# Reordering of the interleaved product jobs in the mixer, the matching weight sums on GpSimd, and a TensorE program whose next layer is emitted inside the expert branch

A Trainium2 kernel in raw Bass, reviewed for correctness before it was run.

## The reference

~~~python
import jax, jax.numpy as jnp
from jax import lax
import numpy as np
D_MODEL = 1024
BATCH = 1
SEQ = 256
DEPTH = 2
MEM_LEN = 256
MIX_WIDTH = D_MODEL
HG_WIDTH = MIX_WIDTH // 2
HG_HEADS = 4
HG_DK = HG_WIDTH // HG_HEADS
HG_DV = HG_WIDTH // HG_HEADS
HG_CHUNK = 64
ATT_WIDTH = MIX_WIDTH - HG_WIDTH
ATT_HEADS = 8
ATT_DH = ATT_WIDTH // ATT_HEADS
DILATED_PATTERNS = ((128, 1), (512, 4), (2048, 16))
ROPE_THETA = 10000.0
X_HEADS = 4
X_DH = D_MODEL // X_HEADS
N_GROUPS = 4
EXPERTS_PER_GROUP = 4
N_EXPERTS = N_GROUPS * EXPERTS_PER_GROUP
TOP_K_IN_GROUP = 2
EXPERT_FF = 512
NORM_EPS = 1e-6
IN_PROJ_WIDTH = 4 * HG_WIDTH + 3 * ATT_WIDTH
IN_SPLITS = (HG_WIDTH, 2 * HG_WIDTH, 3 * HG_WIDTH, 4 * HG_WIDTH,
             4 * HG_WIDTH + ATT_WIDTH, 4 * HG_WIDTH + 2 * ATT_WIDTH)
kernel_name = 'hybrid_hgrn2_dilated_attn_hmoe'
F32 = jnp.float32
def rms_norm(x, g):
    xf = x.astype(F32)
    y = xf * lax.rsqrt(jnp.mean(xf * xf, axis=-1, keepdims=True) + NORM_EPS)
    return (y * g.astype(F32)).astype(x.dtype)
def rope(t, positions):
    dh = t.shape[-1]
    inv = ROPE_THETA ** (-jnp.arange(0, dh, 2, dtype=F32) / dh)
    ang = positions.astype(F32)[:, None, :, None] * inv
    cos, sin = jnp.cos(ang), jnp.sin(ang)
    t1, t2 = jnp.split(t, 2, axis=-1)
    return jnp.concatenate([t1 * cos - t2 * sin, t2 * cos + t1 * sin], axis=-1)
def chunked_gated_recurrence(q, k, v, logf):
    B, H, S, dk = q.shape
    dv = v.shape[-1]
    nc = S // HG_CHUNK
    def chunks(t):
        return t.reshape(B, H, nc, HG_CHUNK, t.shape[-1]).transpose(2, 0, 1, 3, 4)
    causal = jnp.tril(jnp.ones((HG_CHUNK, HG_CHUNK), dtype=bool))
    def step(state, xs):
        qc, kc, vc, gc = xs
        b = jnp.cumsum(gc, axis=-2)
        diff = b[:, :, :, None, :] - b[:, :, None, :, :]
        decay = jnp.exp(jnp.where(causal[:, :, None], diff, -jnp.inf))
        scores = jnp.einsum('bhtk,bhsk,bhtsk->bhts', qc, kc, decay)
        o = (jnp.einsum('bhts,bhsv->bhtv', scores, vc)
             + jnp.einsum('bhtk,bhkv->bhtv', qc * jnp.exp(b), state))
        b_last = b[:, :, -1:, :]
        state = (jnp.exp(b_last)[:, :, 0, :, None] * state
                 + jnp.einsum('bhsk,bhsv->bhkv', kc * jnp.exp(b_last - b), vc))
        return state, o
    state0 = jnp.zeros((B, H, dk, dv), F32)
    _, outs = lax.scan(step, state0, (chunks(q), chunks(k), chunks(v), chunks(logf)))
    return outs.transpose(1, 2, 0, 3, 4).reshape(B, H, S, dv)
def hgrn2_mixer(q, f_logit, i, g, lb, out_gain):
    B, S, _ = q.shape
    def heads(t):
        return t.reshape(B, S, HG_HEADS, -1).transpose(0, 2, 1, 3).astype(F32)
    qh, zf, ih = heads(q), heads(f_logit), heads(i)
    lbh = lb.astype(F32).reshape(HG_HEADS, 1, HG_DK)
    f = lbh + (1.0 - lbh) * jax.nn.sigmoid(zf)
    o = chunked_gated_recurrence(qh, 1.0 - f, ih, jnp.log(f))
    o = o * lax.rsqrt(jnp.mean(o * o, axis=-1, keepdims=True) + NORM_EPS)
    o = o * out_gain.astype(F32).reshape(HG_HEADS, 1, HG_DV)
    o = o.transpose(0, 2, 1, 3).reshape(B, S, HG_WIDTH)
    return (o * jax.nn.silu(g.astype(F32))).astype(q.dtype)
def dilated_branch(q, k, v, dilation, n_back):
    B, H, S, dh = q.shape
    L = S // dilation
    blk = n_back
    nb = -(-L // blk)
    pad = nb * blk - L
    def to_blocks(t):
        t = t.reshape(B, H, L, dilation, dh).transpose(0, 1, 3, 2, 4)
        t = jnp.pad(t, ((0, 0), (0, 0), (0, 0), (0, pad), (0, 0)))
        return t.reshape(B, H, dilation, nb, blk, dh)
    def with_prev(t):
        prev = jnp.pad(t, ((0, 0), (0, 0), (0, 0), (1, 0), (0, 0), (0, 0)))[:, :, :, :-1]
        return jnp.concatenate([prev, t], axis=-2)
    qb = to_blocks(q)
    kk, vv = with_prev(to_blocks(k)), with_prev(to_blocks(v))
    s = jnp.einsum('bhrnqd,bhrnkd->bhrnqk', qb, kk)
    qi = jnp.arange(blk)[:, None]
    kj = jnp.arange(2 * blk)[None, :]
    dist = qi + blk - kj
    band = (dist >= 0) & (dist <= n_back)
    valid = band[None] & ((jnp.arange(nb)[:, None, None] > 0) | (kj[None] >= blk))
    s = jnp.where(valid, s, -jnp.inf)
    m = jnp.max(s, axis=-1)
    p = jnp.exp(s - m[..., None])
    den = jnp.sum(p, axis=-1)
    o = jnp.einsum('bhrnqk,bhrnkd->bhrnqd', p, vv) / den[..., None]
    def from_blocks(t):
        c = t.shape[-1]
        t = t.reshape(B, H, dilation, nb * blk, c)[:, :, :, :L]
        return t.transpose(0, 1, 3, 2, 4).reshape(B, H, S, c)
    return from_blocks(o), from_blocks(m[..., None])[..., 0], from_blocks(den[..., None])[..., 0]
def dilated_attention_mixer(q, k, v, positions):
    B, S, _ = q.shape
    def heads(t):
        return t.reshape(B, S, ATT_HEADS, ATT_DH).transpose(0, 2, 1, 3).astype(F32)
    qh = rope(heads(q), positions) * (ATT_DH ** -0.5)
    kh = rope(heads(k), positions)
    vh = heads(v)
    outs, ms, dens = [], [], []
    for window, dilation in DILATED_PATTERNS:
        o, m, d = dilated_branch(qh, kh, vh, dilation, window // dilation)
        outs.append(o)
        ms.append(m)
        dens.append(d)
    outs, ms, dens = jnp.stack(outs), jnp.stack(ms), jnp.stack(dens)
    wts = dens * jnp.exp(ms - jnp.max(ms, axis=0, keepdims=True))
    wts = wts / jnp.sum(wts, axis=0, keepdims=True)
    o = jnp.sum(wts[..., None] * outs, axis=0)
    return o.transpose(0, 2, 1, 3).reshape(B, S, ATT_WIDTH).astype(q.dtype)
def memory_cross_attention(h, mem_n, wq, wkv, wo):
    B, S, D = h.shape
    q = (h @ wq).reshape(B, S, X_HEADS, X_DH)
    k, v = jnp.split(mem_n @ wkv, 2, axis=-1)
    k = k.reshape(B, MEM_LEN, X_HEADS, X_DH)
    v = v.reshape(B, MEM_LEN, X_HEADS, X_DH)
    s = jnp.einsum('bshd,bmhd->bhsm', q, k).astype(F32) * (X_DH ** -0.5)
    p = jax.nn.softmax(s, axis=-1)
    o = jnp.einsum('bhsm,bmhd->bshd', p, v.astype(F32)).reshape(B, S, D)
    return o.astype(h.dtype) @ wo
def hierarchical_moe(h, w_rg, w_re, w_gate, w_up, w_down):
    B, S, D = h.shape
    t = h.reshape(-1, D)
    g_logits = (t @ w_rg).astype(F32)
    g_prob = jax.nn.softmax(g_logits, axis=-1)
    g_sel = jnp.argmax(g_logits, axis=-1)
    g_onehot = jax.nn.one_hot(g_sel, N_GROUPS, dtype=F32)
    g_w = jnp.sum(g_prob * g_onehot, axis=-1, keepdims=True)
    e_logits = (t @ w_re).astype(F32).reshape(-1, N_GROUPS, EXPERTS_PER_GROUP)
    e_in = jnp.einsum('nge,ng->ne', e_logits, g_onehot)
    top_v, top_i = lax.top_k(e_in, TOP_K_IN_GROUP)
    e_w = jax.nn.softmax(top_v, axis=-1) * g_w
    ids = g_sel[:, None] * EXPERTS_PER_GROUP + top_i
    gates = jnp.einsum('nk,nke->ne', e_w, jax.nn.one_hot(ids, N_EXPERTS, dtype=F32))
    hg = jnp.einsum('nd,edf->nef', t, w_gate)
    hu = jnp.einsum('nd,edf->nef', t, w_up)
    act = (jax.nn.silu(hg.astype(F32)) * hu.astype(F32) * gates[..., None]).astype(t.dtype)
    y = jnp.einsum('nef,efd->nd', act, w_down)
    return y.reshape(B, S, D).astype(h.dtype)
def setup_inputs(seed: int = 0) -> dict:
    key = jax.random.key(seed)
    ks = jax.random.split(key, 24)
    def w(k, shape, fan_in):
        return jax.random.normal(k, shape, F32) * (fan_in ** -0.5)
    def gain(k, shape):
        return 1.0 + 0.02 * jax.random.normal(k, shape, F32)
    return {
        'x': jax.random.normal(ks[0], (BATCH, SEQ, D_MODEL), F32),
        'mem': jax.random.normal(ks[1], (BATCH, MEM_LEN, D_MODEL), F32),
        'positions': (jnp.arange(SEQ, dtype=jnp.int32)[None, :]
                      + jax.random.randint(ks[2], (BATCH, 1), 0, 4096, dtype=jnp.int32)),
        'norm_mix': gain(ks[3], (DEPTH, D_MODEL)),
        'w_in': w(ks[4], (DEPTH, D_MODEL, IN_PROJ_WIDTH), D_MODEL),
        'hg_lower_bounds': 1.0 + 0.1 * jax.random.normal(ks[5], (DEPTH, HG_WIDTH), F32),
        'hg_out_norm': gain(ks[6], (DEPTH, HG_WIDTH)),
        'w_out': w(ks[7], (DEPTH, MIX_WIDTH, D_MODEL), MIX_WIDTH),
        'norm_cross': gain(ks[8], (DEPTH, D_MODEL)),
        'norm_mem': gain(ks[9], (DEPTH, D_MODEL)),
        'wq_x': w(ks[10], (DEPTH, D_MODEL, D_MODEL), D_MODEL),
        'wkv_x': w(ks[11], (DEPTH, D_MODEL, 2 * D_MODEL), D_MODEL),
        'wo_x': w(ks[12], (DEPTH, D_MODEL, D_MODEL), D_MODEL),
        'norm_ffn': gain(ks[13], (DEPTH, D_MODEL)),
        'w_router_group': w(ks[14], (DEPTH, D_MODEL, N_GROUPS), D_MODEL),
        'w_router_expert': w(ks[15], (DEPTH, D_MODEL, N_EXPERTS), D_MODEL),
        'w_gate': w(ks[16], (DEPTH, N_EXPERTS, D_MODEL, EXPERT_FF), D_MODEL),
        'w_up': w(ks[17], (DEPTH, N_EXPERTS, D_MODEL, EXPERT_FF), D_MODEL),
        'w_down': w(ks[18], (DEPTH, N_EXPERTS, EXPERT_FF, D_MODEL), EXPERT_FF),
        'norm_final': gain(ks[19], (D_MODEL,)),
    }
def reference(x, mem, positions, norm_mix, w_in, hg_lower_bounds, hg_out_norm, w_out,
              norm_cross, norm_mem, wq_x, wkv_x, wo_x, norm_ffn, w_router_group,
              w_router_expert, w_gate, w_up, w_down, norm_final):
    lb_sm = jax.nn.softmax(hg_lower_bounds.astype(F32), axis=0)
    lbs = jnp.cumsum(lb_sm, axis=0) - lb_sm[0:1]
    for l in range(DEPTH):
        h = rms_norm(x, norm_mix[l])
        proj = h @ w_in[l]
        hq, hf, hi, hgate, aq, ak, av = jnp.split(proj, IN_SPLITS, axis=-1)
        y_hg = hgrn2_mixer(hq, hf, hi, hgate, lbs[l], hg_out_norm[l])
        y_att = dilated_attention_mixer(aq, ak, av, positions)
        x = x + jnp.concatenate([y_hg, y_att], axis=-1) @ w_out[l]
        x = x + memory_cross_attention(rms_norm(x, norm_cross[l]), rms_norm(mem, norm_mem[l]),
                                       wq_x[l], wkv_x[l], wo_x[l])
        x = x + hierarchical_moe(rms_norm(x, norm_ffn[l]), w_router_group[l], w_router_expert[l],
                                 w_gate[l], w_up[l], w_down[l])
    return rms_norm(x, norm_final)
_drawn_inputs = setup_inputs
def setup_inputs(seed=0):
    import zlib
    import numpy as np
    out = dict(_drawn_inputs(seed))
    spreads = {}
    factors = {'norm_cross': 4.041, 'norm_mem': 3.051, 'norm_final': 2.844}
    for name, (base, spread) in spreads.items():
        noise = np.random.default_rng([zlib.crc32(name.encode()), seed]).standard_normal(out[name].shape)
        drawn = base * np.exp(spread * noise) if base else spread * noise
        out[name] = __import__('jax').numpy.asarray(drawn.astype(out[name].dtype))
    for name, factor in factors.items():
        out[name] = (out[name] * factor).astype(out[name].dtype)
    return out
~~~

## The kernel before

This version passed the check below.

Parts that the change does not touch are left out, as marked.

~~~python
import math
from contextlib import ExitStack
import numpy as np
import concourse.bass as bass
from concourse import mybir
P = 128
ALU = mybir.AluOpType
ACT = mybir.ActivationFunctionType
F32 = mybir.dt.float32
I32 = mybir.dt.int32
BF16 = mybir.dt.bfloat16
AX = mybir.AxisListType.X
D = 1024
C = D // P
T = 256
M = T // P
DEPTH = 2
HG_HEADS = 4
ATT_HEADS = 8
DH = 64
X_HEADS = 4
X_DH = D // X_HEADS
N_GROUPS = 4
N_EXPERTS = 16
FF = 512
W = 512
NEG = -1.0e30
EPS = 1e-6
ROPE_THETA = 10000.0
SLOTS = 6
LATE, KEYS, WORK = SLOTS, SLOTS + 1, SLOTS + 2
LAST_SLOTS = {0: LATE, 5: KEYS, 6: WORK}
UNITS = ["k0", "k1", "v0", "v1", "hf", "hq", "hi", "av", "hg", "aq", "ak", "o0", "o1", "q0", "q1", "p0", "p1"]
SUMS = "sums"
KV_UNITS = 4
PAIRS = N_EXPERTS // 2
TURNS = [("qT", 0), ("kT", 1), ("kT", 0), ("qT", 1)]
FIRST_SEVENTHS = [("m1", "A"), ("m2", "D")]
BETWEEN = [[("m6", "D"), ("m5", "D")], [("m7", "D"), ("m3", "D")], [("hg0", "D")], [("hg1", "D")], [("m4", "D"), ("n1", "A")],
           [("n2", "D"), ("n6", "D")], [("n5", "D"), ("n7", "D")], [("n3", "D"), ("n4", "D")]]
def job_list():
    quarters = [(m, c) for m in range(M) for c in range(2)]
    jobs = [(f"t1_{m}{c}", "D") for m, c in quarters]
    jobs += [(f"{name}{k}", "A") for name in ("hf", "hq") for k in range(2)]
    jobs += FIRST_SEVENTHS
    for j, some in enumerate(BETWEEN):
        jobs += some + [(f"lev{j}_{m}", "D") for m in range(M)]
    jobs += [(f"{name}{m}", "A") for name, m in TURNS]
    jobs += [("cross", "D")]
    jobs += [(f"hp{m}", "D") for m in range(M)]
    jobs += [("s0", "D"), ("s1", "D"), ("s2", "D"), ("t2_0", "A"), ("s3", "D"), ("s4", "D"), ("t2_1", "A"), ("s5", "D")]
    jobs += [(f"et{k}", "DA"[k % 2]) for k in range(6)]
    jobs += [("ap0", "D"), ("ap1", "A")]
    jobs += [(f"wo{n}{m}", "D") for m in range(M) for n in range(2)]
    jobs += [(f"t3_{m}{c}", "D") for m, c in quarters]
    jobs += [(f"qx{k}", "A") for k in range(4)]
    jobs += [(f"sx{g}{m}", "A") for g in range(2) for m in range(M)]
    jobs += [(f"pt0{jb}", "D") for jb in range(2)] + [("px0", "D"), ("px1", "A")]
# ... lines 59 to 62 left out
JOBS = job_list()
NAMES = [n for n, _ in JOBS]
NJ = len(JOBS)
EMPTIER = dict(JOBS)
NTH = {n: sum(w == EMPTIER[n] for _, w in JOBS[:i + 1]) for i, (n, _) in enumerate(JOBS)}
EMPTIED = {w: sum(x == w for _, x in JOBS) for w in "AD"}
FIRST_ROWS = (0, 1)
OPENED_AT = {"wo00": "et0", "wo10": "et0", "wo01": "et2", "wo11": "et2", "ox00": "px2", "ox10": "ox00", "ox01": "ox00", "ox11": "ox00"}
def bank_plan(more):
# ... lines 72 to 75 left out
    for name in NAMES + more:
# ... lines 77 to 79 left out
        if name in more:
            free.sort(key=lambda bank: bank[0] in FIRST_ROWS)
        if name not in begun:
            begin(name)
        free.append((bank_of[name], name))
    return bank_of, before
BANK, BANK_BEFORE = bank_plan(["router_kv0", "router_kv1"])
LAST_USE = {"hf": "hf1", "hq": "hq1", "hi": "m4", "av": "m3", SUMS: "n4", "aq": "n4", "ak": "n3", "hg": "hg1",
            "o0": "wo01", "o1": "wo11", "q0": "qx1", "q1": "qx3", "p0": "ox01", "p1": "ox11"}
def unit_places():
    order = []
    for layer in range(DEPTH):
# ... lines 92 to 95 left out
        n = SLOTS + len(more)
        order += [(layer, (j // 6, j % 6), more.get(j % n)) for j in range(6 * PAIRS)]
    places, at, tenants = {}, 0, {}
    for layer, key, slot in order:
# ... lines 100 to 105 left out
PLACES = unit_places()
SCORES = [(0, (0, 2, 4, 6)), (0, (1, 3, 5, 7)), (1, (0, 2)), (1, (1, 3)), (1, (4, 6)), (1, (5, 7))]
ROUTER_KV = 2
LOOP_KV = 7
OUT_BANK = ((4, 7), (5, 6))
CAP = 64
DENSE_JOBS = 20
DENSE_LINKS = 12
ROUTED_LINKS = 4
def out_order(p):
    return [(n, m) for n in range(2) for m in range(M)] if p + 1 < PAIRS else [(n, m) for m in range(M) for n in range(2)]
def routed_counts():
    done = {(0, "first0"): 1, (0, "first1"): 2}
    for p in range(PAIRS):
        more = p + 1 < PAIRS
        for name in ("gate", "up", "weights", "rows0" if more else None, "act", "rows1" if more else None,
                     "down0", "down1") + tuple(f"out{n}{m}" for n, m in out_order(p)):
# ... lines 123 to 125 left out
ROUTED = routed_counts()
# ... lines 127 to 133 left out
def trunk(nc, x_in, mem_in, pos_in, inv_in, gains_in, og_in, w_mix, w_router, w_experts, nf_in, out):
    ctx = ExitStack()
    with ctx:
        def sb(name, shape, dt=F32):
            return ctx.enter_context(nc.sbuf_tensor(name, shape, dt))
        def sem(name):
            return ctx.enter_context(nc.semaphore(name))
# ... lines 141 to 152 left out
        S = late[:, 2 * M * W:3 * M * W].rearrange("p (m a t) -> p m a t", m=M, a=HG_HEADS)
        PT = sb("PT", [P, 3, ATT_HEADS, P])
# ... lines 155 to 174 left out
        Q = work[:, 0, :].rearrange("p (a t) -> p a t", a=HG_HEADS)
        K = work[:, 1, :].rearrange("p (a t) -> p a t", a=HG_HEADS)
        F = work[:, 2, :].rearrange("p (a t) -> p a t", a=HG_HEADS)
        TOT = work[:, 3, :].rearrange("p (a t) -> p a t", a=HG_HEADS)
        E = work[:, :, :].rearrange("p a b -> p (a b)")
# ... lines 180 to 199 left out
        banks = [ctx.enter_context(nc.psum_tensor(f"bank{i}", [P, W], F32)) for i in range(8)]
# ... lines 201 to 282 left out
        def wait_free(eng, L, key):
# ... lines 284 to 289 left out
            if isinstance(old, tuple):
                eng.wait_ge(slots_read, 3 * PAIRS * l + 3 * old[0] + old[1] // 2 + 1)
            elif old in UNITS[:KV_UNITS]:
                eng.wait_ge(kv_done, 2 * UNITS.index(old) + 2)
# ... lines 294 to 319 left out
        HALF_PI = float(np.pi / 2)
# ... lines 321 to 339 left out
        by_slot = nc.dram_tensor("by_slot", (N_EXPERTS * CAP, D), F32, kind="Internal").ap()
# ... lines 341 to 355 left out
        one1 = wsm[:, 184:216].rearrange("p (m n) -> p m n", m=M)
        def either_way(eng, L, routed, dense, routed_first=None, routed_last=None, dense_first=None, dense_last=None):
            eng.wait_ge(flag_done, L + 1)
            fullest = eng.value_load(most[0:1, 0:1], min_val=0, max_val=T)
            with eng.If(fullest > CAP):
# ... lines 361 to 366 left out
            with eng.Else():
                if routed_first:
                    routed_first()
                for p in range(PAIRS):
                    routed(p)
                if routed_last:
                    routed_last()
        block = ctx.enter_context(nc.Block())
        @block.sync
        def _(sp):
# ... lines 377 to 382 left out
            for L in range(DEPTH):
                for u, name in enumerate(UNITS):
# ... lines 385 to 390 left out
                    load(slot, w_mix[L, u, :, :])
                for p in range(PAIRS):
                    for s in range(6):
                        wait_free(sp, L, (p, s))
# ... lines 395 to 397 left out
        def _(pe):
# ... lines 399 to 416 left out
            def project(L, name, lhs, m, w):
# ... lines 418 to 420 left out
                close(last)
            def project_T(L, name, rhs, w, n2, halves=()):
                b = open_bank(L, name)
                for k in range(2):
                    for c in range(C):
                        if halves and k == 0 and c % 4 == 0:
                            wait_emptied(pe, L, halves[c // 4])
                        last = nc.tensor.matmul(b[:, k * T:(k + 1) * T], w[:, c, (n2 + k) * P:(n2 + k + 1) * P],
                                                rhs[:, c, :], start=(c == 0), stop=(c == C - 1))
                close(last)
# ... lines 431 to 440 left out
                            last = nc.tensor.matmul(b[:, k * T:(k + 1) * T], w[:, c, n:n + P], memory[:, c, :], start=(c == 0), stop=(c == C - 1))
                        else:
                            last = nc.tensor.matmul(b[:, :], memory[:, c, (j % 2) * P:(j % 2 + 1) * P], w[:, c, :], start=(c == 0), stop=(c == C - 1))
                if chunks[-1] == C - 1:
                    last.then_inc(kv_done, 1)
            def next_kv(j, b, chunks=range(C)):
                pe.wait_ge(kv_loaded, 16 * (j // 2 + 1))
                kv_job(j, b, kv_unit, memT, chunks)
            pe.wait_ge(ident_done, 2)
            memrow = E[:, 0:M * D].rearrange("p (m d) -> p m d", m=M)
            for m in range(M):
                pe.wait_ge(mem_scaled, m + 1)
                for c2 in range(2):
                    b = banks[4 + 2 * m + c2]
                    for k, s in enumerate(by_columns(memrow, m, c2)):
                        last = nc.tensor.transpose(b[:, k * P:(k + 1) * P], s, ident[:, :])
                    last.then_inc(mem_tr, 1)
            pe.wait_ge(mem_gained, 4)
            for L in range(DEPTH):
                if L == 0:
                    for j in range(8):
                        if j == 4:
                            pe.wait_ge(mem_kept, 4)
                        kv_job(j, banks[j], unit(UNITS[j // 2]), hT, parts=lambda half: wait_loaded(pe, L, UNITS[j // 2], half))
                def last_values(chunks):
                    if L:
                        kv_job(7, banks[0], kv_unit, memT, chunks)
                if L:
                    pe.wait_ge(kv_loaded, 64)
                last_values(range(5))
                for m in range(M):
                    pe.wait_ge(normed, 6 * L + m + 1)
                    for c2 in range(2):
                        transposes(L, f"t1_{m}{c2}", by_columns(xs, m, c2))
                    last_values(range(5, 6) if m == 0 else range(6, C))
                for name in ("hf", "hq"):
                    wait_unit(L, name)
                    for k in range(2):
                        project_T(L, f"{name}{k}", hT, unit(name, L), 2 * k, ("t1_10", "t1_11") if (name, k) == ("hf", 0) else ())
                def rows_by(name):
                    wait_unit(L, name[:2])
                    project(L, name, hT, int(name[2]), unit(name[:2], L))
                def seventh(name):
                    one, two, late_sums = ("hi", "av", 4) if name[0] == "m" else ("aq", "ak", 11)
                    t = 0 if name[0] == "m" else 4
                    rows_at, sums_at, weights, weights_at = {
                        "1": (rows_block(0, 0), 0, weight_block(L, one, 0), 0), "2": (rows_block(0, 1), 0, weight_block(L, one, 1), 0),
                        "5": (token_sums(0), 1, weight_block(L, SUMS, 0), t + 1), "6": (token_sums(1), 2, weight_block(L, SUMS, 1), t + 2),
                        "7": (token_sums(2), 3, weight_block(L, two, 0), t + 3), "3": (token_sums(3), 4, weight_block(L, two, 1), 0),
# ... lines 490 to 496 left out
                    if weights_at:
                        pe.wait_ge(weight_sum, 11 * L + weights_at)
                    b = open_bank(L, name)
                    for c in range(4):
                        last = nc.tensor.matmul(b[:, :], rows_at[:, c, :], weights[:, c, :], start=(c == 0), stop=(c == 3))
                    close(last)
                for name, _ in FIRST_SEVENTHS:
                    seventh(name)
                for j, some in enumerate(BETWEEN):
                    for name, _ in some:
                        if name[0] in "mn":
# ... lines 508 to 533 left out
                wait_emptied(pe, L, "lev7_1")
                wait_emptied(pe, L, "m4")
                for m in range(M):
                    if m:
# ... lines 538 to 597 left out
                for m in range(M):
# ... lines 599 to 601 left out
                    for k in (range(2), range(2, 6))[m]:
                        shares_T(k)
                wait_emptied(pe, L, "m3")
                for g in range(2):
                    wait_emptied(pe, L, f"et{4 * g}")
# ... lines 607 to 675 left out
                NR = N_GROUPS + N_EXPERTS
# ... lines 677 to 712 left out
                NE = N_EXPERTS
# ... lines 714 to 720 left out
                def fill(p, s, half=None):
                    for i in range(2) if half is None else (half,):
                        wait_loaded(pe, L, (p, s), i)
                def expert_unit(p, s):
                    return slot_view(PLACES[L, (p, s)][0])
                def routed_job(last):
                    last.then_inc(r_jobs[L], 1)
                def gate_up(p):
                    pe.wait_ge(r_rowsT[L], 2 * p + 2)
                    for g in range(2):
                        for c in range(C):
                            for b2 in range(2):
                                if c % 4 == 0:
                                    fill(p, 2 * g + b2, c // 4)
                                w = expert_unit(p, 2 * g + b2)[:, c * W:(c + 1) * W]
                                last = nc.tensor.matmul(banks[2 + g][b2 * CAP:(b2 + 1) * CAP, :], rows_T_of(p)[:, c, b2 * CAP:(b2 + 1) * CAP],
                                                        w, start=(c == 0), stop=(c == C - 1))
                        routed_job(last)
                fullest = None
                if L + 1 == DEPTH:
                    pe.wait_ge(flag_done, L + 1)
                    fullest = pe.value_load(most[0:1, 0:1], min_val=0, max_val=T)
                pe.wait_ge(r_hot[L], 1)
                for c2 in range(2):
                    for k in range(4):
                        for m in range(M):
                            cols = xs[:, m, (4 * c2 + k) * P:(4 * c2 + k + 1) * P]
                            last = nc.tensor.matmul(banks[FIRST_ROWS[c2]][:, k * P:(k + 1) * P], cols, hot[:, m, :], start=(m == 0), stop=(m == M - 1))
                    routed_job(last)
                router_kv(1, range(3, C))
                if L + 1 < DEPTH:
                    pe.wait_ge(kv_emptied, 8 + ROUTER_KV)
                gate_up(0)
                def rows_transposes(p, c2):
                    if c2 == 0:
                        pe.wait_ge(r_loaded[L][p % 2], 16 * ((p + 1) // 2))
                        if L + 1 < DEPTH:
                            pe.wait_ge(kv_emptied, 8 + min(p - 2 + ROUTER_KV, LOOP_KV - 1) + 1 if p > 1 else 8 + ROUTER_KV)
                    for k in range(4):
                        last = nc.tensor.transpose(banks[c2][:, k * P:(k + 1) * P], rows[p % 2][:, (4 * c2 + k) * P:(4 * c2 + k + 1) * P], ident[:, :])
                    routed_job(last)
                def routed(p):
                    if p:
                        gate_up(p)
                    pe.wait_ge(r_hot[L], p + 2)
                    if p:
                        pe.wait_ge(r_added[L], 4 + 4 * p)
                    for m in range(M):
                        last = nc.tensor.transpose(banks[7][:, m * P:(m + 1) * P], gated[:, m, :], ident[:, :])
                    routed_job(last)
                    if p + 1 < PAIRS:
                        rows_transposes(p + 1, 0)
                    pe.wait_ge(r_act[L], p + 1)
                    for k in range(4):
                        last = nc.tensor.transpose(banks[4][:, k * P:(k + 1) * P], ract_of[L][:, k * P:(k + 1) * P], ident[:, :])
                    routed_job(last)
                    if p + 1 < PAIRS:
                        rows_transposes(p + 1, 1)
                    pe.wait_ge(r_evac[L], 4 * p + 2)
                    for n in range(2):
                        for c in range(4):
                            for b2 in range(2):
                                if n == 0 and c % 2 == 0:
                                    fill(p, 4 + b2, c // 2)
                                w = expert_unit(p, 4 + b2)[:, c * D + n * W:c * D + (n + 1) * W]
                                last = nc.tensor.matmul(banks[5 + n][b2 * CAP:(b2 + 1) * CAP, :], ractT_of[L][:, c, b2 * CAP:(b2 + 1) * CAP],
                                                        w, start=(c == 0), stop=(c == 3))
                        routed_job(last)
# ... lines 789 to 792 left out
                    if L + 1 < DEPTH and ROUTER_KV + p < LOOP_KV:
                        pe.wait_ge(r_rowsT[L], 2 * p + 4)
                        next_kv(ROUTER_KV + p, banks[0])
                def dense(p):
                    n4 = 4 * p + 4
                    for b2 in range(2):
                        for s in (b2, 2 + b2):
                            fill(p, s)
                            w = expert_unit(p, s).rearrange("p (c n) -> p c n", c=C)
                            for m in range(M):
                                if s < 2:
                                    pe.wait_ge(d_act[L], n4 + 2 * b2)
                                for c in range(C):
                                    last = nc.tensor.matmul(banks[(0 if s < 2 else 2) + m][:, :], hT[:, c, m * P:(m + 1) * P],
                                                            w[:, c, :], start=(c == 0), stop=(c == C - 1))
                                last.then_inc(d_jobs[L], 1)
                        for m in range(M):
                            pe.wait_ge(d_act[L], n4 + 2 * b2 + m + 1)
                            pe.wait_ge(d_actT[L], n4 + 2 * b2 + m)
                            for k in range(4):
                                last = nc.tensor.transpose(banks[4][:, k * P:(k + 1) * P], actb_of[L][:, m, k * P:(k + 1) * P], ident[:, :])
                            last.then_inc(d_jobs[L], 1)
                            pe.wait_ge(d_actT[L], n4 + 2 * b2 + m + 1)
                            if m == 0:
                                fill(p, 4 + b2)
                            w = expert_unit(p, 4 + b2).rearrange("p (c n) -> p c n", c=4)
                            for n in range(2):
                                pe.wait_ge(d_added[L], 2 * n4 + 4 * b2 + 2 * m)
                                for c in range(4):
                                    last = nc.tensor.matmul(banks[5 + n][:, :], actT_of[L][:, c, :], w[:, c, n * W:(n + 1) * W],
                                                            start=(c == 0), stop=(c == 3))
                                last.then_inc(d_jobs[L], 1)
                def routed_banks():
                    pe.wait_ge(r_added[L], 4 * PAIRS + 4)
                def dense_start():
                    if L + 1 < DEPTH:
                        pe.wait_ge(kv_emptied, 8 + ROUTER_KV)
                def dense_banks():
                    pe.wait_ge(d_added[L], 8 * PAIRS + 8)
                    if L + 1 < DEPTH:
                        for j in range(ROUTER_KV, LOOP_KV):
                            next_kv(j, banks[j])
                if L + 1 < DEPTH:
                    either_way(pe, L, routed, dense, None, routed_banks, dense_start, dense_banks)
                else:
                    with pe.If(fullest <= CAP):
                        for p in range(PAIRS):
                            routed(p)
                    with pe.Else():
                        for p in range(PAIRS):
                            dense(p)
        @block.scalar
        def _(act):
            for l in range(DEPTH):
                act.sem_inc(d_actT[l], 4)
            act.dma_start(gains[:, :, 0:36], gains_in).then_inc(gains_loaded, 16)
            act.wait_ge(zeroed, 1)
            nc.scalar.activation(sm[:, 108:109], sm[:, 109:110], ACT.Square)
            for m in range(M):
                act.wait_ge(mem_loaded[m], 16)
                nc.scalar.activation(sq, E[:, m * D:(m + 1) * D], ACT.Square, accum_out=mss[:, m:m + 1]).then_inc(mem_sq, 1)
                act.wait_ge(mem_sq, m + 1)
            for m in range(M):
                for c2 in range(2):
                    act.wait_ge(mem_gained, 2 * m + c2 + 1)
                    nc.scalar.activation(memT[:, 4 * c2:4 * c2 + 4, m * P:(m + 1) * P],
                                         banks[4 + 2 * m + c2][:, :].rearrange("p (c t) -> p c t", c=4), ACT.Copy).then_inc(mem_kept, 1)
            with nc.allow_non_contiguous_dma(reason="small vectors, once"):
                act.dma_start(early[:, 0:M].bitcast(I32), pos_in.rearrange("(m p) -> p m", p=P)).then_inc(angles_loaded, 16)
                act.dma_start(early[:, 64:96], inv_in.partition_broadcast(P)).then_inc(angles_loaded, 16)
            act.wait_ge(lb_max, 1)
            nc.scalar.activation(gains[:, :, 36:40], gains[:, :, 36:40], ACT.Exp).then_inc(lb_exp, 1)
            act.wait_ge(zeroed, 2)
            act.dma_start(by_slot.rearrange("(g p) d -> p g d", p=P), S[:, :, :, :].rearrange("p m a t -> p (m a t)").unsqueeze(1).to_broadcast([P, PAIRS, D]))\
               .then_inc(rows_zeroed, 16)
            act.wait_ge(trig_arg, 1)
# ... lines 869 to 884 left out
            for L in range(DEPTH):
                act.wait_ge(y_done, 2 * L)
                with nc.allow_non_contiguous_dma(reason="one row to all partitions"):
                    act.dma_start(og[:, :], og_in[L:L + 1, :].rearrange("l n -> (l n)").partition_broadcast(P)).then_inc(og_loaded, 16)
                def empty(name, dst, func=ACT.Copy, scale=1.0, view=None):
# ... lines 890 to 922 left out
                for m in range(M):
                    wait_job(act, L, f"hg{m}")
                    nc.scalar.activation(gg[:, m, :], bank(f"hg{m}")[:, :], ACT.Exp, scale=-1.0).then_inc(gate_exp, 1)
                wait_job(act, L, "n1")
                nc.scalar.activation(turned(0, 1), bank("n1")[:, :], ACT.Copy)
                empty("n1", turned(0, 0))
                for name, m in TURNS:
                    w = ("qT", "kT").index(name)
# ... lines 931 to 983 left out
                def first_loads():
                    act.wait_ge(r_sent[L], 16 * 2 * M)
                    for p in (1, 2):
                        load_rows(p)
                def routed(p):
                    act.wait_ge(r_jobs[L], ROUTED[p, "gate"])
                    nc.scalar.activation(rexp_of[L], banks[2][:, :], ACT.Exp, scale=-1.0).then_inc(r_gexp[L], 1)
# ... lines 991 to 1000 left out
                    if L + 1 < DEPTH and ROUTER_KV + p < LOOP_KV:
                        next_kv(ROUTER_KV + p, banks[0])
                def dense(p):
                    n4 = 4 * p + 4
                    for b2 in range(2):
                        for m in range(M):
                            act.wait_ge(d_jobs[L], DENSE_JOBS * p + 10 * b2 + m + 1)
                            act.wait_ge(d_act[L], n4 + 2 * b2)
                            nc.scalar.activation(gexp_of[L][:, m, :], banks[m][:, :], ACT.Exp, scale=-1.0).then_inc(d_gexp[L], 1)
                        for m in range(M):
# ... lines 1011 to 1013 left out
                def dense_last():
                    if L + 1 < DEPTH:
                        for j in range(ROUTER_KV, LOOP_KV):
                            next_kv(j, banks[j])
                either_way(act, L, routed, dense, first_loads, None, None, dense_last)
            squares_of_sums(DEPTH - 1)
            for m in range(M):
# ... lines 1021 to 1025 left out
        def _(pool):
# ... lines 1027 to 1056 left out
            for L in range(DEPTH):
# ... lines 1058 to 1064 left out
                if L:
                    pool.wait_ge(kv_done, 8 * L + 8)
                    nc.gpsimd.memset(S[:, :, :, :], 0.0).then_inc(late_reset, 1)
                def weight_sums(ins):
                    ins.then_inc(weight_sum, 1)
                minus = nc.gpsimd.tensor_tensor
                b11, b21, b12, b22 = (weight_block(L, name, k) for name in ("hi", "av") for k in range(2))
                t1, t2 = weight_block(L, SUMS, 0), weight_block(L, SUMS, 1)
                for half in range(2):
                    wait_loaded(pool, L, "hi", half)
                    wait_loaded(pool, L, "av", half)
                wait_free(pool, L, SUMS)
                weight_sums(minus(t1, b12, b11, ALU.subtract))
                pool.wait_ge(weight_sum, 11 * L + 1)
                weight_sums(minus(t2, b22, t1, ALU.subtract))
                pool.wait_ge(weight_sum, 11 * L + 2)
                weight_sums(minus(b12, b22, b12, ALU.subtract))
                pool.wait_ge(weight_sum, 11 * L + 3)
                tot_n = 0
                pool.wait_ge(f_done, 2 * L + 2)
                for prev, cu in zip([F] + tots, tots):
                    pv = prev.rearrange("p a (b u) -> p a b u", u=2)
                    nc.gpsimd.tensor_tensor(cu, pv[:, :, :, 0], pv[:, :, :, 1], ALU.mult).then_inc(tot_done, 1)
                    tot_n += 1
                    pool.wait_ge(tot_done, 6 * L + tot_n)
                wait_job(pool, L, "m1")
                weight_sums(minus(b11, b21, t2, ALU.subtract))
                pool.wait_ge(weight_sum, 11 * L + 4)
                c11, c21, c12, c22 = (weight_block(L, name, k) for name in ("aq", "ak") for k in range(2))
                for half in range(2):
                    wait_loaded(pool, L, "aq", half)
                    wait_loaded(pool, L, "ak", half)
                wait_job(pool, L, "m5")
                weight_sums(minus(t1, c12, c11, ALU.subtract))
                pool.wait_ge(weight_sum, 11 * L + 5)
                weight_sums(minus(t2, c22, t1, ALU.subtract))
                pool.wait_ge(weight_sum, 11 * L + 6)
                for j in range(7):
                    h = 1 << j
                    tj = [F] + tots
                    for m in range(M):
                        kv = K[:, :, m * P:(m + 1) * P].rearrange("p a (b u i) -> p a b u i", u=2, i=h)[:, :, :, 0, :]
                        tv = tj[j][:, :, m * (P // h):(m + 1) * (P // h)].rearrange("p a (b u) -> p a b u", u=2)[:, :, :, 1]
                        wait_job(pool, L, f"lev{j + 1}_{m}")
                        nc.gpsimd.tensor_tensor(kv, kv, tv.unsqueeze(3).to_broadcast([P, HG_HEADS, P // (2 * h), h]), ALU.mult)\
                          .then_inc(k_done, 1)
                        pool.wait_ge(k_done, 14 * L + 2 * j + m + 1)
                    if j == 0:
                        weight_sums(minus(c12, c22, c12, ALU.subtract))
                        pool.wait_ge(weight_sum, 11 * L + 7)
                    if j in (4, 5):
                        wait_job(pool, L, "n1")
                        for c in (2 * j - 8, 2 * j - 7):
                            weight_sums(minus(c11[:, c, :], c21[:, c, :], t2[:, c, :], ALU.subtract))
                for m in range(M):
                    pool.wait_ge(hms_done, 2 * L + m + 1)
                    root(hrs[:, m, :], hss[:, m, :], P, HG_HEADS).then_inc(hrs_done, 1)
                norm(1)
                norm(2)
                pool.wait_ge(flag_done, L + 1)
                fullest = pool.value_load(most[0:1, 0:1], min_val=0, max_val=T)
                with pool.If(fullest <= CAP):
                    pool.wait_ge(rows_zeroed, 16)
                    pool.wait_ge(r_slots[L], 1)
                    for m in range(M):
                        for k in range(2):
                            nc.gpsimd.indirect_dma_start(out=by_slot, out_offset=bass.IndirectOffsetOnAxis(ap=sloti[:, 2 * m + k:2 * m + k + 1], axis=0),
                                                         in_=xs[:, m, :], in_offset=None).then_inc(r_sent[L], 16)
            for m in range(M):
                pool.wait_ge(sq_done, 6 * DEPTH + m + 1)
                add_halves(m)
                root(rstd[:, m:m + 1], ss[:, m:m + 1], D, 1).then_inc(rstd_done, 1)
        @block.vector
        def _(dve):
            chain = Chain(dve, dve_chain)
            link = chain.link
            V = nc.vector
            for l in range(DEPTH):
                dve.sem_inc(d_act[l], 4)
                dve.sem_inc(d_added[l], 8)
                dve.sem_inc(r_added[l], 4)
            for m in range(M):
                dve.wait_ge(mem_loaded[m], 16)
# ... lines 1148 to 1160 left out
            link(V.tensor_tensor(mx, lb[0], lb[1], ALU.max))
            V.tensor_tensor(ex[0], lb[0], mx, ALU.subtract)
            V.tensor_tensor(ex[1], lb[1], mx, ALU.subtract).then_inc(lb_max, 1)
            dve.wait_ge(angles_loaded, 32)
            link(V.tensor_copy(posf, early[:, 0:M].bitcast(I32)))
# ... lines 1166 to 1171 left out
            MAGIC = 1.5 * 2.0 ** 23
# ... lines 1173 to 1176 left out
            for table, shift in ((red, 0.25), (ang, 0.0)):
                link(V.tensor_scalar(turns, ang, 1.0 / two_pi, shift, ALU.mult, ALU.add))
                link(V.tensor_scalar(turns, turns, MAGIC, None, ALU.add))
                link(V.tensor_scalar(turns, turns, MAGIC, None, ALU.subtract))
                link(V.scalar_tensor_tensor(table, turns, -c1, ang, ALU.mult, ALU.add))
                link(V.scalar_tensor_tensor(table, turns, -c2, table, ALU.mult, ALU.add))
# ... lines 1183 to 1190 left out
            tmp = PT[:, 2, 0, :].bitcast(I32)
            ge, le, m4, m16 = (PT[:, 2, k, :] for k in range(1, 5))
            V.tensor_scalar(ge, dif, float(P), None, ALU.is_ge)
            V.tensor_scalar(le, dif, float(P), None, ALU.is_le)
            link(V.tensor_scalar(tmp, dif, 3, None, ALU.bitwise_and))
            link(V.tensor_scalar(m4, tmp, 0.0, None, ALU.is_equal))
            link(V.tensor_scalar(tmp, dif, 15, None, ALU.bitwise_and))
            link(V.tensor_scalar(m16, tmp, 0.0, None, ALU.is_equal))
            V.tensor_scalar(before[:, :], dif, float(P), None, ALU.is_gt)
            V.memset(ones[:, :], 1.0)
            V.tensor_scalar(base16, io16, float(CAP), None, ALU.mult)
            LN2, LN1_5 = math.log(2.0), math.log(1.5)
            lnc, far = PT[:, 2, 5, :], PT[:, 2, 0, :]
            link(V.tensor_scalar(lnc, m4, LN2, None, ALU.mult))
            link(V.scalar_tensor_tensor(lnc, m16, LN1_5, lnc, ALU.mult, ALU.add))
            link(V.tensor_scalar(bias0[:, :], le, 1.0, -NEG, ALU.subtract, ALU.mult))
            link(V.tensor_tensor(bias0[:, :], bias0[:, :], lnc, ALU.add))
            link(V.tensor_scalar(bias10[:, :], m4, 1.0, -NEG, ALU.subtract, ALU.mult))
            link(V.scalar_tensor_tensor(bias10[:, :], m16, LN2, bias10[:, :], ALU.mult, ALU.add))
            link(V.tensor_tensor(far, lnc, bias10[:, :], ALU.subtract))
# ... lines 1211 to 1234 left out
            for L in range(DEPTH):
# ... lines 1236 to 1456 left out
                dve.wait_ge(lexp_done, 2 * L + 1)
                V.tensor_tensor(e2.unsqueeze(2), top8[:, :, 1:2], top8[:, :, 0:1], ALU.subtract).then_inc(lmax_done, 1)
                wait_job(dve, L, "rank")
                bk = bank("rank")
# ... lines 1461 to 1487 left out
                def taken(semaphore, value):
                    dve.wait_ge(semaphore, value)
                    dve.sem_inc(slots_read, 1)
                def routed(p):
                    inner = Chain(dve, r_chain[L], ROUTED_LINKS * p + 1)
                    for m in range(M):
# ... lines 1494 to 1510 left out
                    for n, m in out_order(p):
                        dve.wait_ge(r_jobs[L], ROUTED[p, f"out{n}{m}"])
                        xv = x[:, m, n * W:(n + 1) * W]
                        V.tensor_tensor(xv, banks[OUT_BANK[n][m]][:, :], xv, ALU.add).then_inc(r_added[L], 1)
                        if p + 1 == PAIRS:
                            dve.wait_ge(r_added[L], 4 * PAIRS + 1 + 2 * m + n)
                            dve.sem_inc(x_done, 1)
                    assert inner.n == ROUTED_LINKS
                def gates_of_all():
# ... lines 1520 to 1524 left out
                    start.link(V.tensor_tensor(gates[:, :, :], gates[:, :, :], one1[:, :, :], ALU.add))
                def dense(p):
                    inner = Chain(dve, d_chain[L], DENSE_LINKS * p + 2)
                    jobs = DENSE_JOBS * p
                    for b2 in range(2):
# ... lines 1530 to 1537 left out
                        for m in range(M):
                            for n in range(2):
                                dve.wait_ge(d_jobs[L], jobs + 10 * b2 + 4 + 3 * m + 1 + n + 1)
                                xv = x[:, m, n * W:(n + 1) * W]
                                gate = gates[:, m, 2 * p + b2:2 * p + b2 + 1]
                                V.scalar_tensor_tensor(xv, banks[5 + n][:, :], gate, xv, ALU.mult, ALU.add).then_inc(d_added[L], 1)
                    for done in (12, 14, 20):
                        taken(d_jobs[L], jobs + done)
                    assert inner.n == DENSE_LINKS
                def all_added():
                    dve.wait_ge(d_added[L], 8 * PAIRS + 8)
                    dve.sem_inc(x_done, 4)
                dve.wait_ge(flag_done, L + 1)
                either_way(dve, L, routed, dense, None, None, gates_of_all, all_added)
            dve.wait_ge(nf_loaded, 16)
# ... lines 1553 to 1557 left out
_INS = ["x", "mem", "positions", "inv", "gains", "hg_out_norm", "w_mix", "w_router", "w_experts", "norm_final"]
# ... lines 1559 to 1568 left out
def kernel(**inputs):
# ... lines 1570 to 1586 left out
    args = [nc.dram_tensor(f"in_{n}", a[n].shape, _mybir.dt.from_np(a[n].dtype), kind="ExternalInput").ap() for n in _INS]
    out = nc.dram_tensor("out", (T, D), F32, kind="ExternalOutput").ap()
# ... lines 1589 to 1592 left out
~~~

## The change

The change spreads the second group of seven Strassen-style products more evenly among the eight recurrence levels, so TensorE always has independent work between levels. GpSimd's weight sums move with it: `t2` after level step 0, `c12` after step 1, and one `c11` chunk in each of steps 2 to 5. On TensorE the layer loop becomes `layers_from(L, sums_read)`, called again inside each branch of the routed/dense test. On the routed path, layer 1's last value job can then start before the final expert sums of layer 0 are read, with that wait deferred to `sums_read()`.

~~~diff
--- before.py
+++ after.py
@@ -35,10 +35,10 @@
 KV_UNITS = 4
 PAIRS = N_EXPERTS // 2
 TURNS = [("qT", 0), ("kT", 1), ("kT", 0), ("qT", 1)]
 FIRST_SEVENTHS = [("m1", "A"), ("m2", "D")]
-BETWEEN = [[("m6", "D"), ("m5", "D")], [("m7", "D"), ("m3", "D")], [("hg0", "D")], [("hg1", "D")], [("m4", "D"), ("n1", "A")],
-           [("n2", "D"), ("n6", "D")], [("n5", "D"), ("n7", "D")], [("n3", "D"), ("n4", "D")]]
+BETWEEN = [[("m6", "D"), ("m5", "D")], [("m7", "D"), ("m3", "D")], [("hg0", "D")], [("n1", "A"), ("n2", "D")],
+           [("n6", "D"), ("n5", "D")], [("hg1", "D")], [("n7", "D"), ("n3", "D")], [("n4", "D"), ("m4", "D")]]
 def job_list():
     quarters = [(m, c) for m in range(M) for c in range(2)]
     jobs = [(f"t1_{m}{c}", "D") for m, c in quarters]
     jobs += [(f"{name}{k}", "A") for name in ("hf", "hq") for k in range(2)]
@@ -455,9 +455,9 @@
                     for k, s in enumerate(by_columns(memrow, m, c2)):
                         last = nc.tensor.transpose(b[:, k * P:(k + 1) * P], s, ident[:, :])
                     last.then_inc(mem_tr, 1)
             pe.wait_ge(mem_gained, 4)
-            for L in range(DEPTH):
+            def layers_from(L, sums_read=None):
                 if L == 0:
                     for j in range(8):
                         if j == 4:
                             pe.wait_ge(mem_kept, 4)
@@ -467,8 +467,10 @@
                         kv_job(7, banks[0], kv_unit, memT, chunks)
                 if L:
                     pe.wait_ge(kv_loaded, 64)
                 last_values(range(5))
+                if sums_read:
+                    sums_read()
                 for m in range(M):
                     pe.wait_ge(normed, 6 * L + m + 1)
                     for c2 in range(2):
                         transposes(L, f"t1_{m}{c2}", by_columns(xs, m, c2))
@@ -735,12 +737,10 @@
                                 w = expert_unit(p, 2 * g + b2)[:, c * W:(c + 1) * W]
                                 last = nc.tensor.matmul(banks[2 + g][b2 * CAP:(b2 + 1) * CAP, :], rows_T_of(p)[:, c, b2 * CAP:(b2 + 1) * CAP],
                                                         w, start=(c == 0), stop=(c == C - 1))
                         routed_job(last)
-                fullest = None
-                if L + 1 == DEPTH:
-                    pe.wait_ge(flag_done, L + 1)
-                    fullest = pe.value_load(most[0:1, 0:1], min_val=0, max_val=T)
+                pe.wait_ge(flag_done, L + 1)
+                fullest = pe.value_load(most[0:1, 0:1], min_val=0, max_val=T)
                 pe.wait_ge(r_hot[L], 1)
                 for c2 in range(2):
                     for k in range(4):
                         for m in range(M):
@@ -821,27 +821,24 @@
                                 for c in range(4):
                                     last = nc.tensor.matmul(banks[5 + n][:, :], actT_of[L][:, c, :], w[:, c, n * W:(n + 1) * W],
                                                             start=(c == 0), stop=(c == 3))
                                 last.then_inc(d_jobs[L], 1)
-                def routed_banks():
-                    pe.wait_ge(r_added[L], 4 * PAIRS + 4)
-                def dense_start():
+                with pe.If(fullest <= CAP):
+                    for p in range(PAIRS):
+                        routed(p)
+                    if L + 1 < DEPTH:
+                        layers_from(L + 1, lambda: pe.wait_ge(r_added[L], 4 * PAIRS + 4))
+                with pe.Else():
                     if L + 1 < DEPTH:
                         pe.wait_ge(kv_emptied, 8 + ROUTER_KV)
-                def dense_banks():
-                    pe.wait_ge(d_added[L], 8 * PAIRS + 8)
+                    for p in range(PAIRS):
+                        dense(p)
                     if L + 1 < DEPTH:
+                        pe.wait_ge(d_added[L], 8 * PAIRS + 8)
                         for j in range(ROUTER_KV, LOOP_KV):
                             next_kv(j, banks[j])
-                if L + 1 < DEPTH:
-                    either_way(pe, L, routed, dense, None, routed_banks, dense_start, dense_banks)
-                else:
-                    with pe.If(fullest <= CAP):
-                        for p in range(PAIRS):
-                            routed(p)
-                    with pe.Else():
-                        for p in range(PAIRS):
-                            dense(p)
+                        layers_from(L + 1, lambda: pe.wait_ge(d_added[L], 8 * PAIRS + 8))
+            layers_from(0)
         @block.scalar
         def _(act):
             for l in range(DEPTH):
                 act.sem_inc(d_actT[l], 4)
@@ -1096,10 +1093,8 @@
                     wait_loaded(pool, L, "ak", half)
                 wait_job(pool, L, "m5")
                 weight_sums(minus(t1, c12, c11, ALU.subtract))
                 pool.wait_ge(weight_sum, 11 * L + 5)
-                weight_sums(minus(t2, c22, t1, ALU.subtract))
-                pool.wait_ge(weight_sum, 11 * L + 6)
                 for j in range(7):
                     h = 1 << j
                     tj = [F] + tots
                     for m in range(M):
@@ -1109,14 +1104,16 @@
                         nc.gpsimd.tensor_tensor(kv, kv, tv.unsqueeze(3).to_broadcast([P, HG_HEADS, P // (2 * h), h]), ALU.mult)\
                           .then_inc(k_done, 1)
                         pool.wait_ge(k_done, 14 * L + 2 * j + m + 1)
                     if j == 0:
+                        weight_sums(minus(t2, c22, t1, ALU.subtract))
+                        pool.wait_ge(weight_sum, 11 * L + 6)
+                    if j == 1:
                         weight_sums(minus(c12, c22, c12, ALU.subtract))
                         pool.wait_ge(weight_sum, 11 * L + 7)
-                    if j in (4, 5):
+                    if 2 <= j <= 5:
                         wait_job(pool, L, "n1")
-                        for c in (2 * j - 8, 2 * j - 7):
-                            weight_sums(minus(c11[:, c, :], c21[:, c, :], t2[:, c, :], ALU.subtract))
+                        weight_sums(minus(c11[:, j - 2, :], c21[:, j - 2, :], t2[:, j - 2, :], ALU.subtract))
                 for m in range(M):
                     pool.wait_ge(hms_done, 2 * L + m + 1)
                     root(hrs[:, m, :], hss[:, m, :], P, HG_HEADS).then_inc(hrs_done, 1)
                 norm(1)
~~~

## The check

The check is the build for the chip, then a run in the instruction-level simulator with its race detector on. The run must end, and the outputs must be finite and agree with the reference within bounds. The ways it can end:

A. it passes
B. a data race: two accesses to the same memory (SBUF, PSUM or DRAM) that nothing orders, a PSUM bank conflict among them
C. a semaphore race: a wait that different increments can meet, or an increment or clear that is not ordered with a wait and can change what the wait sees
D. deadlock or hang: instructions wait on each other for ever, whether the build finds the cycle, the simulator stops, or the run times out
E. NaN or inf turns up in an output or on the way
F. wrong values: finite, but they differ from the reference by more than the check allows
G. a read of memory that was never written or still holds another tile's data, or an access out of bounds
H. the build refuses the kernel: no space, an operand or instruction that the hardware rules do not allow, or a check of the builder such as low-precision accumulation
I. the chip stops the program with an error

## The review, before the run

**Job order against ScalarE's program (least trusted).** `BETWEEN` fixes the order in which TensorE produces jobs and the bank each one takes. ScalarE's program is not in the diff, and it still runs in this order:

- `for m in range(M): wait_job(act, L, f"hg{m}")`, with the gate's `Exp`;
- only then `wait_job(act, L, "n1")`, a copy, and `empty("n1", turned(0, 0))`.

The old list produced `hg0`, `hg1`, `n1`, so this matched. The new list produces `hg0` in group 2, `n1` in group 3 and `hg1` in group 5. ScalarE therefore cannot release `n1` until TensorE has finished `hg1`.

**Does TensorE need `n1` released before `hg1`?** Numbering `JOBS` from 0:

- `t1` 0–3, `hf`/`hq` 4–7, `m1` 8, `m2` 9;
- `m6` 10, `m5` 11, `lev0` 12–13, `m7` 14, `m3` 15, `lev1` 16–17;
- `hg0` 18, `lev2` 19–20;
- `n1` 21, `n2` 22, `lev3` 23–24, `n6` 25, `n5` 26, `lev4` 27–28, `hg1` 29.

`bank_plan` visibly returns each finished job's bank with `free.append((bank_of[name], name))`. The sort for the `more` names implies that banks are taken from the front. No `OPENED_AT` entry applies this early, so job i rotates through eight banks. 29 − 21 = 8, so `BANK_BEFORE["hg1"]` is `n1`.

`open_bank(L, "hg1")` must wait for ScalarE's sixth release: `hf0`, `hf1`, `hq0`, `hq1`, `m1`, `n1`. ScalarE stands at `wait_job(act, L, "hg1")` with five. Each waits for the other, in layer 0. The Trainium skill's architecture overview says engines run independent instruction streams joined only by semaphores, and its PSUM page calls ScalarE's queue strict FIFO, so nothing on ScalarE can overtake that wait. Before the change, `hg1` was job 21 and followed `lev0_1` (13), so no cycle existed.

**The same cycle through VectorE.** VectorE's code here is hidden. `n2` is released by "D", and as a Winograd sum it must add to the `turned(0, 0)` that ScalarE fills from `n1`. VectorE would then stop at `n2`, before it releases `lev3` and prepares later levels. TensorE may therefore stall even before `hg1`. This second path ends in the same place and does not depend on the bank rotation.

**GpSimd sums.** Safe. Increments per layer are still 11: b side 4, `t1` 5, `t2` 6, `c12` 7, four `c11` chunks 8–11. `n5` needs 5, `n6` needs 6 and `n7` needs 7, all produced at or before step 1, which waits only for `lev2`. `t2` is overwritten after `m5`, hence after `m6` has read it. `c11` is overwritten only after `wait_job(pool, L, "n1")`, and `n1` precedes `lev3`.

**Weight slots.** `LAST_USE` still holds: `n4` is last for `aq` and the sums, `n3` for `ak`, `m4` for `hi`, `hg1` for `hg`. `m4` frees later, which only delays loads not needed before it.

**TensorE recursion.** Safe as read. Each call has its own `L`, so the lambdas capture the finished layer. Only one branch executes, so increments are not doubled.

**Deferred `r_added` wait.** Value job 7 writes `banks[0]`, while the outstanding sums use banks 4–7 through `OUT_BANK`. `gate_up(7)` waits `r_rowsT >= 16`, so the last row transposes have left bank 0. `sums_read()` comes before the `t1` transposes. The dense path waits `d_added >= 8 * PAIRS + 8` before its value jobs.

**Earlier flag read.** `flag_done` is now awaited before `r_hot` in layer 0 too, the placement layer 1 already used.

**Numerics, shapes, dtypes.** Each product's operands are unchanged, and the n products keep their relative order. Nothing new is read unwritten.

Chances: A 5%, B 2%, C 1%, D 89%, E 0.5%, F 1%, G 0.5%, H 0.5%, I 0.5%.

Forecast: D

## The result

The version deadlocked.

~~~text
DeadlockException: Deadlock detected!
simulate(): machine quiescent with 17 timeline(s) still parked — deadlock:
  core 0 I-10322: parked on SemWait { wait: SyncWait { sync_type: semaphore, id: 146, ant_name: Some("emptied_by_scalar"), wait_mode: sem_ge_imm, wait_value: Some(6), wait_reg: None }, receive_overhead_ns: 11 }
  core 0 I-790: parked on SemWait { wait: SyncWait { sync_type: semaphore, id: 154, ant_name: Some("q_done"), wait_mode: sem_ge_imm, wait_value: Some(7), wait_reg: None }, receive_overhead_ns: 12 }
  core 0 I-83: parked on SemWait { wait: SyncWait { sync_type: semaphore, id: 145, ant_name: Some("job_done"), wait_mode: sem_ge_imm, wait_value: Some(38), wait_reg: None }, receive_overhead_ns: 0 }
  core 0 I-8931: parked on SemWait { wait: SyncWait { sync_type: semaphore, id: 145, ant_name: Some("job_done"), wait_mode: sem_ge_imm, wait_value: Some(30), wait_reg: None }, receive_overhead_ns: 8 }
  core 0 I-8933: parked on DeviceAcquire { device: Engine { engine: Activation, component: WAIT_STAGE }, role: OTHER, parts: DeviceParts { mask: 65535, mode: 0 } }
  core 0 I-8935: parked on DeviceAcquire { device: Engine { engine: Activation, component: WAIT_STAGE }, role: OTHER, parts: DeviceParts { mask: 65535, mode: 0 } }
  core 0 I-8937: parked on DeviceAcquire { device: Engine { engine: Activation, component: WAIT_STAGE }, role: OTHER, parts: DeviceParts { mask: 65535, mode: 0 } }
  core 0 I-8939: parked on DeviceAcquire { device: Engine { engine: Activation, component: WAIT_STAGE }, role: OTHER, parts: DeviceParts { mask: 65535, mode: 0 } }
  core 0 I-8941: parked on DeviceAcquire { device: Engine { engine: Activation, component: WAIT_STAGE }, role: OTHER, parts: DeviceParts { mask: 65535, mode: 0 } }
  core 0 I-8943: parked on DeviceAcquire { device: Engine { engine: Activation, component: WAIT_STAGE }, role: OTHER, parts: DeviceParts { mask: 65535, mode: 0 } }
  core 0 I-8945: parked on DeviceAcquire { device: Engine { engine: Activation, component: WAIT_STAGE }, role: OTHER, parts: DeviceParts { mask: 65535, mode: 0 } }
  core 0 I-8947: parked on DeviceAcquire { device: Engine { engine: Activation, component: WAIT_STAGE }, role: OTHER, parts: DeviceParts { mask: 65535, mode: 0 } }
  core 0 I-9830: parked on SemWait { wait: SyncWait { sync_type: semaphore, id: 145, ant_name: Some("job_done"), wait_mode: sem_ge_imm, wait_value: Some(28), wait_reg: None }, receive_overhead_ns: 35 }
  core 0 I-9832: parked on DeviceAcquire { device: Engine { engine: Pool
~~~

## The repair

A later version passed the same check. Against the failing version:

~~~diff
--- before.py
+++ after.py
@@ -914,21 +914,22 @@
                     empty(f"hf{k}", F[:, 2 * k:2 * k + 2, :], ACT.Exp, -1.0, halves(f"hf{k}"))
                 for k in range(2):
                     empty(f"hq{k}", Q[:, 2 * k:2 * k + 2, :], view=halves(f"hq{k}"))
                 wait_job(act, L, "m1")
                 nc.scalar.activation(hi[:, 1, :], bank("m1")[:, :], ACT.Copy)
                 empty("m1", hi[:, 0, :])
                 for m in range(M):
                     wait_job(act, L, f"hg{m}")
                     nc.scalar.activation(gg[:, m, :], bank(f"hg{m}")[:, :], ACT.Exp, scale=-1.0).then_inc(gate_exp, 1)
-                wait_job(act, L, "n1")
-                nc.scalar.activation(turned(0, 1), bank("n1")[:, :], ACT.Copy)
-                empty("n1", turned(0, 0))
+                    if m == 0:
+                        wait_job(act, L, "n1")
+                        nc.scalar.activation(turned(0, 1), bank("n1")[:, :], ACT.Copy)
+                        empty("n1", turned(0, 0))
                 for name, m in TURNS:
                     w = ("qT", "kT").index(name)
                     empty(f"{name}{m}", attT[:, 4 * w:4 * w + 4, m * P:(m + 1) * P], scale=(DH ** -0.5 if w == 0 else 1.0),
                           view=bank(f"{name}{m}")[:, :].rearrange("p (g t) -> p g t", t=P))
                 for m in range(M):
                     wait_job(act, L, f"hp{m}")
                     nc.scalar.activation(rot[:, m * W:(m + 1) * W], bank(f"hp{m}")[:, :], ACT.Square).then_inc(hsq_done, 1)
                 for m in range(M):
                     empty(f"t2_{m}", hT[:, 0:4, m * P:(m + 1) * P], view=bank(f"t2_{m}")[:, :].rearrange("p (c t) -> p c t", c=4))
~~~

## Why

**The lines.** The new `BETWEEN` puts `[("n1", "A"), ("n2", "D")]` before lev3 and moves `[("hg1", "D")]` to before lev5. ScalarE's program was not changed to match. It runs `for m in range(M):` with `wait_job(act, L, f"hg{m}")`, and only after both trips reaches `wait_job(act, L, "n1")` and `empty("n1", turned(0, 0))`. It therefore cannot release `n1` before TensorE finishes `hg1`.

**The numbers.** Counting jobs from 1 in layer 0: `n1` is 22, `n2` 23, lev3 24–25, `n6` 26, `n5` 27, `lev4_0` 28, `hg1` 30 and `m4` 38. ScalarE's releases are `hf0`, `hf1`, `hq0`, `hq1`, `m1`, `n1`, so `n1` is the sixth. The message fits each count:

- `job_done` ≥ 30 is ScalarE at `hg1`. The next parked entries sit at `engine: Activation`.
- `job_done` ≥ 28 is GpSimd at `wait_job(pool, L, f"lev{j + 1}_{m}")` with j = 3, m = 0.
- `job_done` ≥ 38 fits the sync engine waiting to reuse the slot of `hi`, whose `LAST_USE` is `m4`.
- `emptied_by_scalar` ≥ 6 is a wait for `n1`'s release.
- `q_done` ≥ 7 is the fifth wait.

The last two waiters are not named. The identifiers rise in the order of the engine blocks: 83, 790, 8931, 9830, 10322. By that order I-790 (`q_done`) is TensorE and I-10322 (`emptied_by_scalar`) is VectorE. This is inferred.

**The cycle, in code order.**

- ScalarE: the wait for `hg1` comes first, the release of `n1` after it.
- VectorE: the wait for that release comes first. The seventh `q_done` comes after it, if VectorE posts that semaphore, whose lines are left out.
- TensorE: the `q_done` wait comes first, `hg1` after it. GpSimd has passed its lev3 waits, so TensorE is past `lev3_1` and has not finished `lev4_0`.

So ScalarE waits for TensorE, TensorE for VectorE, and VectorE for ScalarE. GpSimd and the sync engine only stand behind them. The `job_done` and `emptied_by_scalar` values are below one layer's totals, so this is layer 0.

In the old list `hg0`, `hg1`, `n1` came in ScalarE's order, so no cycle existed. The job and release counts stayed right because `NTH` and the job numbers are computed from `JOBS`. Only the hand-written order of waits went stale.

**The repair.** Under `if m == 0:` it moves the `n1` wait, the copy and `empty("n1", turned(0, 0))` between the two gate jobs. ScalarE now follows the production order `hg0`, `n1`, `hg1`, and posts its sixth release without needing `hg1`. This cures the fault: no wait is dropped and no value altered.

The repair changes nothing else. `layers_from`, the deferred `r_added` and `d_added` waits, the earlier flag read, the GpSimd weight sums and the new `BETWEEN` order all stand in the version that passed. They have nothing to do with the hang, except that `BETWEEN` exposed ScalarE's order.

**Not settled.** The `q_done` rule, the exact VectorE line that waits for `n1`, and the TensorE job that holds the `q_done` wait are left out; `lev4_0` is the likeliest. The other possible cycle, `hg1` waiting for `n1`'s bank, was not reached.

## On a chip

It would hang on a chip too, since each engine runs its own instruction stream and none of the three semaphores could reach its value. The Trainium skill's page Debugging Trainium Hangs lists an unsatisfiable set of semaphore waits among the usual causes of a hang, which ends at the execution timeout. No chip run is shown.

## The review in hindsight

The review was right in letter and cause. The deciding step was to set the new job list beside ScalarE's unchanged program: "ScalarE therefore cannot release `n1` until TensorE has finished `hg1`." Its forecast that ScalarE would stand at `wait_job(act, L, "hg1")` with five releases matches the message.

One point of emphasis differs from the run. The review put the bank path first: "`open_bank(L, "hg1")` must wait for ScalarE's sixth release". The run stopped earlier. GpSimd was still waiting for job 28, `lev4_0`, so TensorE never reached job 30, and its own wait was most likely `q_done` ≥ 7. The waiter on `emptied_by_scalar` ≥ 6 was most likely VectorE. A reader who sees that 6 could take it for proof of the bank path, which it is not.

The path named second, with VectorE stopping at `n2` and TensorE stalling before `hg1`, is the one the message fits. The sentence that it "ends in the same place" holds for the outcome and for ScalarE's wait; the cycle itself holds three engines and stops TensorE some jobs sooner, as the review had allowed. That path did not need the bank rotation, but it leaned on VectorE lines that are left out; the bank path was not reached, so the run neither confirms nor refutes it.

## What to carry to other kernels

When a shared job list is reordered, walk every engine's hand-written program against the new order. Counts derived from the list can stay correct while the order of waits goes stale. For each consumer, check that no release needed by an earlier job stands behind a wait for a later job, and follow the chain through third engines as well as direct pairs. When reading a deadlock message, find which engine holds each wait before deciding which cycle closed; the same semaphore value can fit two stories.
